# A change to a kernel

A Trainium2 kernel in Tile. Each change is traced through the code before it is run; then its result is given, and at the end why.

## The inputs

From the reference program:

~~~python
D_MODEL = 1024
BATCH = 1
SEQ = 1024
DEPTH = 1
DEC_BATCH = 8
DEC_SEQ = 8
PAST_LEN = 8192
PAGE_SIZE = 128
D_FF = 2816
POOL_WINDOWS = (2, 4, 8, 16)
N_POOL_GROUPS = 4
POOL_WIDTH = D_MODEL
POOL_GROUP = POOL_WIDTH // N_POOL_GROUPS
POOL_HIST = 16 - 1
SSD_EXPAND = 2
D_INNER = SSD_EXPAND * D_MODEL
SSD_HEAD_DIM = 64
N_SSD_HEADS = D_INNER // SSD_HEAD_DIM
N_SSD_GROUPS = 4
HEADS_PER_GROUP = N_SSD_HEADS // N_SSD_GROUPS
D_STATE = 128
CONV_WIDTH = 4
BC_DIM = N_SSD_GROUPS * D_STATE
CONV_DIM = D_INNER + 2 * BC_DIM
CHUNK = 128
N_BRANCHES = 2
IN_PROJ_DIM = POOL_WIDTH + D_INNER + CONV_DIM + N_SSD_HEADS + N_BRANCHES * D_MODEL
EPS = 1e-6
kernel_name = 'hybrid_pool_ssd_macaron_step'
~~~

The reference program's inputs, by name, type and shape:

~~~text
x_prompt: float32 [1, 1024, 1024]
x_sample: float32 [8, 8, 1024]
state_pool: float32 [1, 8, 15, 1024]
state_conv: float32 [1, 8, 3, 3072]
state_ssm: float32 [1, 8, 32, 64, 128]
norm_ffn1: float32 [1, 1024]
ffn1_w_in: float32 [1, 1024, 5632]
ffn1_w_out: float32 [1, 2816, 1024]
norm_mix: float32 [1, 1024]
w_in: float32 [1, 1024, 8224]
pool_w_group: float32 [1, 4, 256, 256]
pool_scale: float32 [1, 1024]
pool_w_out: float32 [1, 1024, 1024]
conv_w: float32 [1, 4, 3072]
conv_b: float32 [1, 3072]
dt_bias: float32 [1, 32]
a_log: float32 [1, 32]
d_skip: float32 [1, 32]
ssd_norm: float32 [1, 2048]
ssd_w_out: float32 [1, 2048, 1024]
w_o: float32 [1, 1024, 1024]
norm_ffn2: float32 [1, 1024]
ffn2_w_in: float32 [1, 1024, 5632]
ffn2_w_out: float32 [1, 2816, 1024]
norm_final: float32 [1024]
~~~

## The kernel

This version passes the check below. Parts that the changes do not touch are left out, as marked.

~~~python
from contextlib import ExitStack
import concourse.bass as bass
import concourse.tile as tile
from concourse import mybir
from concourse.masks import make_identity
from concourse._compat import with_exitstack
F32 = mybir.dt.float32
F32R = mybir.dt.float32r
I32 = mybir.dt.int32
AF = mybir.ActivationFunctionType
ALU = mybir.AluOpType
P = 128
D = 1024
KD = D // P
FF = 2816
NFF = FF // P
SEQ = 1024
NB, NT = 8, 8
NS = NB * NT
EPS = 1e-6
HIST = 15
CH = 128
NH, NG, HPG, HD, DS = 32, 4, 8, 64, 128
CONVD = 3072
OFF_U, OFF_Z, OFF_X, OFF_B, OFF_C = 0, 1024, 3072, 5120, 5632
OFF_DT, OFF_G0, OFF_G1 = 6144, 6176, 7200
HALVES = (0, 1)
NTOK = (512, 576)
PIECES = (((0, 512),), ((0, 288), (288, 576)), ((0, 256),), ((256, 576),))
HALF_OF = (0, 1, 1, 1)
NPAIR = (256, 288)
N_ACT, N_PAIR, N_BIG, N_PD = 42, 8, 3, 4
N_RAW, N_W = 6, 3
N_FX, N_S, N_PDF = 17, 4, 6
N_PLAIN, N_APART = (3, 2), 1
N_GATE = (6, 4)
PRODUCTS = (("1", 0), ("2", 1), ("6", 0), ("5", 2), ("7", 0), ("3", 2), ("4", 0))
N_FP = 4
STEP = (5.0, 3.8)
STEP_S = 1.0
POST, RIPE = 1.0, 3.0
GP = (1.5, 1.2)
HN_AT, HN_PACE, HN_R = 3.0, 3.0, 2.0
MP = 2.0
R_WAIT0 = 3.5
R_WAIT = 0.5
F_Y = 0.5
X1_AT = 4.0
T_AT, T_PACE = 2.0, 1.5
TURN_AT, CONST_AT = 60.0, 40.0
HP, HP_ST, HP_EV, HP_SC = 40, 0, 60, 80
SETS = (((0,), (1,), (2,), (3,)), ((0, 1), (2,), (3,)))
PART_AT, PART_W, PART_PACE = 20.0, 6.0, 3.0
NKK, NQ, NA = NFF // 2, 272, 32
# ... lines 55 to 60 left out
IN_PAIRS = "457"
RES2 = {2: (0, (4, 5, 6, 7)), 3: (0, (0, 1, 2, 3)), 4: (1, (0, 1, 2, 3)), 5: (1, (4, 5, 6, 7))}
X_AT, X_PACE, X_LAG, X_LAG_END = 2.0, 1.6, 6, 4
RES_PACE = 3.0
SUM_PACE = 1.5
# ... lines 66 to 75 left out
):
    nc = tc.nc
    V, S, T, G = nc.vector, nc.scalar, nc.tensor, nc.gpsimd
    dma = nc.sync.dma_start
    cp = ctx.enter_context(tc.tile_pool(name="const", bufs=1))
    sp = ctx.enter_context(tc.tile_pool(name="work", bufs=2))
    dp = ctx.enter_context(tc.tile_pool(name="dram", bufs=1, space=bass.MemoryType.DRAM))
    uid = [0]
    def nm(s):
        uid[0] += 1
        return f"{s}_{uid[0]}"
    def act(shape=(P, 576), dt=F32, name="a"):
        return sp.tile(list(shape), dt, tag="act", bufs=N_ACT, name=nm(name))
    def pair(n, name="hl"):
        t = sp.tile([P, 2, 576], F32R, tag="pair", bufs=N_PAIR, name=nm(name))
        return t[:, 0, :n], t[:, 1, :n], t
    stage = {}
    def open_stage(name, npd):
        st = ExitStack()
        stage["p"] = st.enter_context(tc.tile_pool(name=name, bufs=2))
        stage["ps"] = st.enter_context(tc.tile_pool(name=name + "_psum", bufs=8, space=bass.MemoryType.PSUM))
        stage["npd"], stage["name"] = npd, name
        return st
    def big(dt=F32, name="b"):
        return stage["p"].tile([P, 4, 576], dt, tag="big", bufs=N_BIG, name=nm(name))
    def small(shape, name="s", bufs=2, dt=F32, pool=None):
        return (pool or stage["p"]).tile(list(shape), dt, tag=name, bufs=bufs, name=nm(name))
    def fx(dt=F32, name="x"):
        if stage["name"] == "mix":
            return act((P, 576), dt, name)
        return stage["p"].tile([P, 592], dt, tag="fx", bufs=N_FX, name=nm(name))
    def psum(tag="ps", name="ps"):
        npd = stage["npd"]
        return stage["ps"].tile([P, 512], F32, tag=tag, bufs=npd if tag == "pd" else 8 - npd, name=nm(name))
    pe = [0.0]
    chains = []
    class Chain:
        def __init__(self, gen, delay):
            self.gen, self.due, self.done = gen, pe[0] + delay, False
        def step(self):
            try:
                self.due = pe[0] + (next(self.gen) or 0.0)
            except StopIteration:
                self.done = True
                chains.remove(self)
    def start(gen, delay=0.0):
        c = Chain(gen, delay)
        chains.append(c)
        return c
    def later(delay, fn):
        def g():
            fn()
            return
            yield
        return start(g(), delay)
    def hold_back(d):
        for c in chains:
            c.due += d
    def finish(c):
        while not c.done:
            c.step()
    def tick():
        while chains:
            c = min(chains, key=lambda q: q.due)
            if c.due > pe[0]:
                return
            c.step()
    def mm(out, lhsT, rhs, start=True, stop=True, free=False):
        T.matmul(out, lhsT, rhs, start=start, stop=stop, skip_group_check=free)
        pe[0] += max(out.free_size(), 64) / 2400.0 * (1 if rhs.dtype == F32R else 4)
    def tr(out, in_, idn):
        T.transpose(out, in_, idn)
        pe[0] += 0.107
    def const(shape, src, name):
        t = cp.tile(list(shape), F32, tag=name, name=name)
        nc.scalar.dma_start(t, src)
        return t
    ident = cp.tile([P, P], F32, tag="ident", name="ident")
    make_identity(nc, ident)
    ones = cp.tile([P, P], F32, tag="ones", name="ones")
    G.memset(ones, 1.0)
    mhalf = cp.tile([P, 8], F32, tag="mhalf", name="mhalf")
    G.memset(mhalf, -0.5)
    rows = []
    def row_vec(src1d, n):
        rows.append((src1d, n))
        return sum(r[1] for r in rows[:-1])
    i_g1 = row_vec(norm_ffn1[0], KD)
    nr0 = KD
    i_gm = row_vec(norm_mix[0], KD)
    i_g2 = row_vec(norm_ffn2[0], KD)
    i_ps = row_vec(pool_scale[0], KD)
    i_sn = row_vec(ssd_norm[0], 16)
    i_cb = row_vec(conv_b[0], 24)
    i_cw = [row_vec(conv_w[0, j], 24) for j in range(2)]
    nr1 = sum(r[1] for r in rows)
    i_cw += [row_vec(conv_w[0, j], 24) for j in range(2, 4)]
    nr = sum(r[1] for r in rows)
    cols = cp.tile([P, nr], F32, tag="cols", name="cols")
    def load_cols(lo_, hi_):
        rt = act((P, P), name="rows")
        at = 0
        for src, n in rows:
            if lo_ <= at < hi_:
                (dma if lo_ else nc.scalar.dma_start)(rt[at - lo_ : at - lo_ + n, :], src.rearrange("(k p) -> k p", p=P))
            at += n
        yield 8
        pt = psum("ps", "prow")
        tr(pt[:, : hi_ - lo_], rt[: hi_ - lo_, :], ident[: hi_ - lo_, : hi_ - lo_])
        V.tensor_copy(cols[:, lo_:hi_], pt[:, : hi_ - lo_])
    tri = cp.tile([P, P], F32, tag="tri", name="tri")
    strict = cp.tile([P, P], F32, tag="strict", name="strict")
    tri_s = cp.tile([NS, NS], F32, tag="tri_s", name="tri_s")
    strict_s = cp.tile([NS, NS], F32, tag="strict_s", name="strict_s")
    bsel = cp.tile([NS, NB], F32, tag="bsel", name="bsel")
    bsel3 = cp.tile([96, 4], F32, tag="bsel3", name="bsel3")
    invcnt = cp.tile([P, 16], F32, tag="invcnt", name="invcnt")
    dtb = cp.tile([NH, 1], F32, tag="dtb", name="dtb")
    Abc = cp.tile([P, NH], F32, tag="Abc", name="Abc")
    Dcol = cp.tile([P, 16], F32, tag="Dcol", name="Dcol")
    hp = [0]
    late = []
    def load_consts():
        yield from load_cols(nr0, nr1)
        yield from load_cols(nr1, nr)
        for t, src in ((tri, c_tri), (strict, c_strict), (tri_s, c_tri_s), (strict_s, c_strict_s), (bsel, c_bsel),
                       (invcnt, c_invcnt.partition_broadcast(P)), (dtb, dt_bias[0].rearrange("(h o) -> h o", o=1)),
                       (Abc, a_log[0].partition_broadcast(P))):
            hold(t, late[1][:1, 0, :1])
            dma(t, src)
        dsk = d_skip[0].rearrange("(q h) -> h q", h=2)
        for hh in range(2):
            hold(Dcol[hh * HD :], late[1][hh * HD : hh * HD + 1, 0, :1])
            dma(Dcol[hh * HD : (hh + 1) * HD, :], dsk[hh].partition_broadcast(HD))
        for i in range(3):
            hold(bsel3[i * 32 :], late[1][i * 32 : i * 32 + 1, 0, :1])
            dma(bsel3[i * 32 : (i + 1) * 32, :], c_bsel[0:32, 0:4])
        yield 12
        S.activation(Abc, Abc, AF.Exp)
        V.tensor_scalar_mul(Abc, Abc, -1.0)
    xspill = [[dp.tile([P, NTOK[h]], F32, tag=f"xs{h}_{m}", name=f"xspill{h}_{m}") for m in range(KD)] for h in HALVES]
    accd = [[dp.tile([P, NTOK[h]], F32, tag=f"ac{h}_{m}", name=f"accd{h}_{m}") for m in range(KD)] for h in HALVES]
    acs_d = [dp.tile([4, NH, CH], F32, tag=f"acsd{h}", name=f"acsd{h}") for h in HALVES]
    eac_d = [dp.tile([4, NH, CH], F32, tag=f"eacd{h}", name=f"eacd{h}") for h in HALVES]
    acs_sd = dp.tile([NH, NS], F32, tag="acssd", name="acssd")
    cd_sd = dp.tile([NH, NB], F32, tag="cdsd", name="cdsd")
    dtd_sd = dp.tile([NS, NH], F32, tag="dtdsd", name="dtdsd")
    def spill(name, n):
        return [[dp.tile([P, NTOK[h]], F32, tag=f"{name}{h}_{k}", name=f"{name}{h}_{k}") for k in range(n)] for h in HALVES]
    convd, zd, gd, dhd, dld = (spill(*a) for a in (("cv", 24), ("zd", 16), ("gd", 16), ("dh", KD), ("dl", KD)))
    xnd = [dp.tile([P, NTOK[0]], F32, tag=f"xn{k}", name=f"xnd{k}") for k in range(KD)]
    dtp = [dp.tile([P, 576], F32, tag=f"dtp{h}", name=f"dtp{h}") for h in HALVES]
    ahead = {}
    def hold(t, src):
        G.tensor_copy(t[:1, :1], src)
    def load_w(w, k0, nk, c0, ncol=P, behind=None, keep=False, pin=lambda i: i):
        if (k0, c0) in ahead:
            return ahead.pop((k0, c0))
        if (w.tensor.name, k0, c0) in parted:
            nth[0] += 1
            out = []
            for t, src in zip(("wh", "wl"), parted[w.tensor.name, k0, c0]):
                if nth[0] % 2:
                    o = sp.tile([P, 4 * P], F32, tag="wraw", bufs=N_RAW, name=nm(t)).bitcast(F32R)
                else:
                    o = sp.tile([P, 4 * P], F32R, tag=t, bufs=N_W, name=nm(t))
                o = o[:, : nk * P]
                dma(o.bitcast(F32), src)
                out.append(o.rearrange("p (k c) -> p k c", c=ncol))
            return tuple(out)
        raw, wh, wl = (sp.tile([P, 4 * P], d, tag=t, bufs=n, name=nm(t))[:, : nk * ncol]
                       for t, d, n in (("wraw", F32, N_RAW), ("wh", F32R, N_W), ("wl", F32R, N_W)))
        if behind is not None:
            hold(raw, behind)
        dma(raw.rearrange("p (k c) -> p k c", c=ncol),
            w[k0 * P : (k0 + nk) * P, c0 : c0 + ncol].rearrange("(k p) c -> p k c", p=P))
        with tc.high_priority(hp[0]):
            pin(S.activation(wh, raw, AF.Copy))
            pin(V.tensor_tensor(wl, raw, wh.bitcast(F32), op=ALU.subtract))
        if keep:
            to = [dp.tile([P, nk * P], F32, tag=nm("part"), name=nm("part")) for _ in range(2)]
            for a, b in zip(to, (wh, wl)):
                dma(a, b.bitcast(F32))
            parted[w.tensor.name, k0, c0] = to
        return wh.rearrange("p (k c) -> p k c", c=ncol), wl.rearrange("p (k c) -> p k c", c=ncol)
    parted, nth = {}, [0]
    def part(w, chunks, wait=PART_W, pace=PART_PACE):
        for k0, nk, c0 in chunks:
            t = fx(name="pr")[:, : nk * P]
            dma(t.rearrange("p (k c) -> p k c", c=P),
                w[k0 * P : (k0 + nk) * P, c0 : c0 + P].rearrange("(k p) c -> p k c", p=P))
            yield wait
            a = fx(F32R, "ph")[:, : nk * P]
            split(t, a, t.bitcast(F32R))
            yield 2.0
            to = [dp.tile([P, nk * P], F32, tag=nm("part"), name=nm("part")) for _ in range(2)]
            dma(to[0], a.bitcast(F32))
            dma(to[1], t)
            parted[w.tensor.name, k0, c0] = to
            yield max(pace - 2.0, 0.5)
    def products(out, Wh, Wl, kk, cs, xs, k, nk):
        for ps_, (W, lo_) in enumerate(((Wh, False), (Wh, True), (Wl, False))):
            for (h, fh, fl), pts in zip(xs, out):
                X = (fl if lo_ else fh)[k]
                for pt, (a, b) in zip(pts, PIECES[h]):
                    mm(pt[:, : b - a], W[:, kk, cs], X[:, a:b],
                       start=(k == 0 and ps_ == 0), stop=(k == nk - 1 and ps_ == 2))
    def banks(xs, tag, name):
        return [[psum(tag, name) for _ in PIECES[x[0]]] for x in xs]
    def dense(w, rk0, nk, c0, xs, tag="pd", name="pd", keep=False):
        out = banks(xs, tag, name)
        for kb in range(0, nk, 4):
            n4 = min(4, nk - kb)
            wh, wl = load_w(w, rk0 + kb, n4, c0, keep=keep and xs[0][0] == 0)
            for kk in range(n4):
                products(out, wh, wl, kk, slice(0, P), xs, kb + kk, nk)
                tick()
        return out
    def dense2(w, rk0, c0, xs, tags=("pd", "pd"), name="pd"):
        wh, wl = load_w(w, rk0, 2, c0, 2 * P)
        for j in range(2):
            out = banks(xs, tags[j], name)
            for k in range(2):
                products(out, wh, wl, k, slice(j * P, (j + 1) * P), xs, k, 2)
            yield out
            tick()
    def split(src, hi, lo, scale=1.0):
        S.activation(hi, src, AF.Identity, scale=scale)
        if isinstance(scale, float) and scale == 1.0:
            V.tensor_tensor(lo, src, hi.bitcast(F32), op=ALU.subtract)
        else:
            V.scalar_tensor_tensor(lo, src, scale, hi.bitcast(F32), op0=ALU.mult, op1=ALU.subtract)
    def rsqrt(r, ss):
        G.tensor_tensor(r, ss, mhalf[: ss.shape[0], : ss.shape[1]], op=ALU.pow)
    def along(out, r, i, n=P):
        tr(out, r[:n, i : i + 1].broadcast_to([n, P]), ident[:n, :n])
    def rstd(tiles, h, count, out, pace=1.0):
        N = NTOK[h]
# ... lines 314 to 325 left out
        pt = psum("ps", "pss")
# ... lines 327 to 349 left out
    def scaled(out, pts, h, r):
        for pt, (a, b) in zip(pts, PIECES[h]):
            V.tensor_tensor(out[:, a:b], pt[:, : b - a], r[:, a:b], op=ALU.mult)
    def func(out, pts, h, f, scale=1.0):
        for pt, (a, b) in zip(pts, PIECES[h]):
            S.activation(out[:, a:b], pt[:, : b - a], f, scale=scale)
    def wino_weights(w, ka, kb, nk, ca, cb, raws=None):
        if raws is None:
            raws = wino_raw(w, ka, kb, nk, ca, cb)
        a11, a12, a21, a22 = raws
        def add(a, b, op, name):
            t = stage["p"].tile([P, 4 * P], F32, tag="wsum", bufs=N_S, name=nm(name))[:, : nk * P]
            with tc.high_priority(hp[0]):
                G.tensor_tensor(t, a, b, op=op)
            return t
        def parts(a):
            wh, wl = (sp.tile([P, 4 * P], F32R, tag=t, bufs=N_W, name=nm(t))[:, : nk * P] for t in ("wh", "wl"))
            with tc.high_priority(hp[0]):
                S.activation(wh, a, AF.Copy)
                V.tensor_tensor(wl, a, wh.bitcast(F32), op=ALU.subtract)
            return wh.rearrange("p (k c) -> p k c", c=P), wl.rearrange("p (k c) -> p k c", c=P)
# ... lines 371 to 381 left out
    def wino_raw(w, ka, kb, nk, ca, cb):
        out = []
        for k0, c0 in ((ka, ca), (kb, ca), (ka, cb), (kb, cb)):
            raw = sp.tile([P, 4 * P], F32, tag="wraw", bufs=N_RAW, name=nm("wraw"))[:, : nk * P]
            dma(raw.rearrange("p (k c) -> p k c", c=P), w[k0 * P : (k0 + nk) * P, c0 : c0 + P].rearrange("(k p) c -> p k c", p=P))
            out.append(raw)
        return out
    def wino(weights, nk, xs, after, beside=True):
        banks = [[None] * 3 for _ in xs]
        for (p, b), (wh, wl) in zip(PRODUCTS, weights):
# ... lines 392 to 412 left out
    def combine(h, xn, hi, lo, hl, X, pace, gate=None):
# ... lines 414 to 421 left out
        def sub(out, a, b):
            if gate is None:
                G.tensor_tensor(out, a, b, op=ALU.subtract)
                return
            with tc.issue_after(gate):
                G.tensor_tensor(out, a, b, op=ALU.subtract)
        def put(src, p, a=None, b=None):
            both = None
            if a is None:
                t = act((P, 576), F32R, "X")
                a, b = t[:, f], t[:, s_]
                both = t[:, : 2 * n].rearrange("p (a b) -> p a b", a=2)
            S.activation(a, src, AF.Copy)
            V.tensor_tensor(b, src, a.bitcast(F32), op=ALU.subtract)
            X[p].append((a, b) if h else both)
# ... lines 437 to 454 left out
    def ffn_in(wi, ff, xs):
        out = {}
        def after0(p, i, bk):
            A, B, C = bk
# ... lines 459 to 465 left out
            def halves(o, x):
                G.tensor_tensor(o, x[:, f], x[:, s_], op=ALU.add)
# ... lines 468 to 472 left out
            elif p == "6":
                S.copy(v[:, : 2 * n], A)
                if len(xs) == 1:
                    tc.keep_in_program_order(S.activation(g[:, f], g[:, f], AF.Silu))
            elif p == "5":
                S.copy(t[:, : 2 * n], C)
# ... lines 479 to 491 left out
        def after(p, i, bk):
# ... lines 493 to 496 left out
            A, B, C = (b[:, :n] if b is not None else None for b in bk)
# ... lines 498 to 532 left out
        for pt, (a, b) in zip(pu, PIECES[h]):
# ... lines 534 to 537 left out
    def produced(ff, h, g, spilled=False):
        made[ff, h] = None if spilled else g
        kk, odd = divmod(ff, 2)
        if odd:
            if h == 1:
                dma(xq["5"][kk], g[:, NA : NA + 2 * NQ])
        elif h == 0:
            dma(xq["2"][kk][:, :512], g[:, :512])
        else:
            dma(xq["2"][kk][:, 512 : 512 + NA], g[:, :NA])
        if odd and all((2 * kk + i, q) in made for i in range(2) for q in HALVES):
            summing.append(start(sums(kk), SUM_PACE))
# ... lines 550 to 562 left out
        def both(p, out, x0, x1, y, op):
            G.tensor_tensor(out[:, a], x0[:, a], y[:, b0], op=op)
            G.tensor_tensor(out[:, s], x1[:, :NA], y[:, b1], op=op)
            late_.append((xq[p][kk], out[:, :n]))
        def keep():
            while len(late_) > 1:
                dma(*late_.pop(0))
# ... lines 570 to 594 left out
            def first(gen):
                for p in gen:
                    if p is None:
                        return
                    yield p
# ... lines 600 to 605 left out
    def ffn(wi, wo, prep, after, half=None, side=None, gate=None):
        def plain(x):
            for ff in range(N_PLAIN[x[0]]):
                ffn_in_plain(wi, ff, x)
        X = operands(prep, plain, gate)
# ... lines 611 to 622 left out
    def second_weights(wo, p, kp, n2, m0):
        raws = []
        for x, y in BLOCKS2[p]:
            raw = sp.tile([P, 4 * P], F32, tag="wraw", bufs=N_RAW, name=nm("wraw"))[:, : n2 * 2 * P]
# ... lines 627 to 630 left out
        with tc.high_priority(hp[0]):
            if len(raws) > 1:
                s = stage["p"].tile([P, 4 * P], F32, tag="wsum", bufs=N_S, name=nm("ws"))[:, : n2 * 2 * P]
# ... lines 634 to 637 left out
            if len(raws) > 1 or nth[0] % 5 < 3:
                wh, wl = (sp.tile([P, 4 * P], F32R, tag=t, bufs=N_W, name=nm(t))[:, : n2 * 2 * P] for t in ("wh", "wl"))
            else:
                wh, wl = (stage["p"].tile([P, 4 * P], F32R, tag="wsum", bufs=N_S, name=nm(t))[:, : n2 * 2 * P] for t in ("wh", "wl"))
            S.activation(wh, s, AF.Copy)
            V.tensor_tensor(wl, s, wh.bitcast(F32), op=ALU.subtract)
        return [t.rearrange("p (k c) -> p k c", c=2 * P) for t in (wh, wl)]
    def second(wo, after, half):
# ... lines 646 to 649 left out
            def part_x(t, a):
                S.activation(a[:, :n], t[:, :n], AF.Identity)
                V.tensor_tensor(t[:, :n].bitcast(F32R), t[:, :n], a[:, :n].bitcast(F32), op=ALU.subtract)
                X[p].append((a, t.bitcast(F32R)))
# ... lines 654 to 681 left out
        def add(pt, m, side, c, sign):
# ... lines 683 to 689 left out
            for h, at, of, w in to:
# ... lines 691 to 693 left out
                if new:
                    S.activation(o, pt[:, of : of + w], AF.Copy, scale=0.5 * sign)
                    continue
                V.scalar_tensor_tensor(o, pt[:, of : of + w], 0.5 * sign, o, op0=ALU.mult, op1=ALU.add)
        finish(start(fetch_x(ORDER2[0], range(NKK - 1), 0.0)))
        ahead = []
        for at, p in enumerate(ORDER2):
# ... lines 701 to 718 left out
                                xh, xl = X[p][kp + k]
                                for i, (w, x) in enumerate(((0, xh), (0, xl), (1, xh))):
                                    for c in range(2):
                                        mm(pts[j][c][:, :NQ], W[w][:, k, j * P : (j + 1) * P], x[:, c * NQ : (c + 1) * NQ],
                                           start=kp + k == 0 and i == 0, stop=kp + k == NKK - 1 and i == 2)
                                tick()
                    if at == 0 and m0 == 0 and run[0] == 2:
                        while summing:
                            finish(summing.pop())
                        finish(start(fetch_x(p, range(NKK - 1, NKK), 0.0)))
                with tc.high_priority(HP_EV):
                    for j in range(2):
                        for c in range(2):
                            for y, side, sign in INTO2[p]:
                                add(pts[j][c], 4 * y + m0 + j, side, c, sign)
            if at in RES2:
                finish(res)
            if p == "7":
                after(0, [C[m, 0] for m in range(KD)])
            if p == "3" and half:
                half(1, [C[m, 1] for m in range(KD)])
        after(1, [C[m, 1] for m in range(KD)])
    def rest(c, gen):
        finish(c)
        yield from gen
    xq = {p: [dp.tile([P, 2 * NQ], F32, tag=f"xq{p}_{k}", name=f"xq{p}_{k}") for k in range(NKK)] for p in ORDER2}
    hdram = [[dp.tile([P, NTOK[h]], F32, tag=f"hd{h}_{k}", name=f"hd{h}_{k}") for k in range(NFF)] for h in HALVES]
    def blocks_of(h):
        bl = [(x_prompt[0, (4 * h + i) * P : (4 * h + i + 1) * P, :], i * P, P) for i in range(4)]
        if h == 1:
            bl.append((x_sample.rearrange("b t d -> (b t) d"), 512, NS))
        return bl
    def load_x(h, out):
        N = NTOK[h]
        blocks = blocks_of(h)
        nb = len(blocks)
        ss = small((P, 4, 5), "xss", 2)
        if h == 1:
            G.memset(ss, 1.0)
        raws = []
        for src, _, c in blocks:
            raws.append([])
            for q in range(2):
                t = act((P, 512), name="xin")
                if h == 1:
                    hold(t, late[0][:1, 0, :1])
                dma(t[:c, :], src[:, q * 512 : (q + 1) * 512])
                raws[-1].append(t)
        late.append(ss)
        yield X1_AT if h else 0.2
        if h == 0:
            pts = [psum("pd" if k < 6 else "ps", "ptx") for k in range(KD)]
            for i in range(4):
                cut = slice(i, i + 1)
                for q in range(2):
                    junk = act((P, 512), name="junk")
                    S.activation(junk, raws[i][q], AF.Square, accum_out=ss[:, q, cut])
                V.tensor_tensor(ss[:, 2, cut], ss[:, 0, cut], ss[:, 1, cut], op=ALU.add)
                V.tensor_scalar(ss[:, 2, cut], ss[:, 2, cut], 1.0 / D, EPS, op0=ALU.mult, op1=ALU.add)
                rsqrt(ss[:, 3, cut], ss[:, 2, cut])
                dg = act((P, P), name="dg")
                V.tensor_scalar_mul(dg, ident, ss[:, 3, cut])
                for k in range(KD):
                    mm(pts[k][:, i * P : (i + 1) * P], raws[i][k // 4][:, (k % 4) * P : (k % 4 + 1) * P], dg)
                yield 0.5
            yield from leave_x(h, out, pts, None)
            return
        for i, (_, c0, c) in enumerate(blocks):
            for q in range(2):
                junk = act((P, 512), name="junk")
                S.activation(junk[:c], raws[i][q][:c], AF.Square, accum_out=ss[:c, q, i : i + 1])
            yield 0.5
        v = ss[:, 0, :nb]
        V.tensor_tensor(v, v, ss[:, 1, :nb], op=ALU.add)
        V.tensor_scalar(v, v, 1.0 / D, EPS, op0=ALU.mult, op1=ALU.add)
        rsqrt(ss[:, 2, :nb], v)
        yield 0.5
        dg = act((P, 576), name="dg")
        dg = [dg[:, i * P : i * P + b[2]] for i, b in enumerate(blocks)]
        for i, (_, c0, c) in enumerate(blocks):
            V.tensor_scalar_mul(dg[i][:c, :c], ident[:c, :c], ss[:c, 2, i : i + 1])
        pq = psum("ps", "pxs")
        for k in range(KD):
            mm(pq[:, k * NS : (k + 1) * NS], raws[4][k // 4][:NS, (k % 4) * P : (k % 4 + 1) * P], dg[4][:NS, :NS])
        def turned(k):
            pt = psum("ps", "ptx")
            for i in range(4):
                mm(pt[:, i * P : (i + 1) * P], raws[i][k // 4][:, (k % 4) * P : (k % 4 + 1) * P], dg[i])
            return pt
        yield from leave_x(h, out, turned, pq)
    def leave_x(h, out, pts, pq):
        N = NTOK[h]
        hi, lo, xn, hl = [None] * KD, [None] * KD, [None] * KD, [None] * KD
        for k in range(KD):
            pt = pts(k) if h else pts[k]
            x = fx(name="xn") if k >= 4 else act((P, 576), name="xn")
            a, b, both = (act((P, 576), F32R, "hi"), act((P, 576), F32R, "lo"), None) if h else pair(576)
            g = cols[:, i_g1 + k : i_g1 + k + 1]
            S.activation(x[:, :512], pt, AF.Copy, scale=g)
            if h == 0 and k % 2:
                S.activation(a[:, :512], pt, AF.Copy, scale=g)
            else:
                V.tensor_scalar_mul(a[:, :512], pt, g)
            if h == 1:
                ps_ = pq[:, k * NS : (k + 1) * NS]
                S.activation(x[:, 512:N], ps_, AF.Copy, scale=g)
                V.tensor_scalar_mul(a[:, 512:N], ps_, g)
            (G if k % 2 and h else V).tensor_tensor(b[:, :N], x[:, :N], a[:, :N].bitcast(F32), op=ALU.subtract)
            hi[k], lo[k], xn[k], hl[k] = a, b, x, both
            yield 0.9
        out.append((h, hi, lo, xn, hl))
    def turn_x(h):
        for q in range(2):
            x = [fx(name="xr") for _ in range(4)]
            for src, c0, c in blocks_of(h):
                t = fx(name="xin2")
                dma(t[:c, :512], src[:, q * 512 : (q + 1) * 512])
                yield 7.0
                pt = psum("ps", "ptr")
                for k in range(4):
                    tr(pt[:, k * P : k * P + c], t[:c, k * P : (k + 1) * P], ident[:c, :c])
                for k in range(4):
                    (V.tensor_copy if k % 2 else S.copy)(x[k][:, c0 : c0 + c], pt[:, k * P : k * P + c])
                yield 2.0
            for k in range(4):
                dma(xspill[h][q * 4 + k], x[k][:, : NTOK[h]])
    def norm_parts(xt, h, gi, out, pace=1.0, away=None, pace_r=None):
        N = NTOK[h]
        rr = []
        yield from rstd([t[:, :N] for t in xt], h, D, rr, pace_r or pace)
        hi, lo, xn, hl = [], [], [], []
        for k in range(KD):
            x = fx(name="xn") if k >= 4 and not away else act((P, 576), name="xn")
            a, b, both = (act((P, 576), F32R, "hi"), act((P, 576), F32R, "lo"), None) if h else pair(576)
            V.scalar_tensor_tensor(x[:, :N], xt[k][:, :N], cols[:, gi + k : gi + k + 1], rr[0], op0=ALU.mult, op1=ALU.mult)
            split(x[:, :N], a[:, :N], b[:, :N])
            hi.append(a)
            lo.append(b)
            xn.append(x)
            hl.append(both)
            yield pace
            if away:
                dma(away[k], x[:, :N])
        out.append((h, hi, lo, xn, hl))
    wi1 = ffn1_w_in[0]
    prep1m = [None, None]
    def after1(h, xt):
        o = []
        if h == 0:
            prep1m[0] = start(norm_parts(xt, 0, i_gm, o, HN_PACE, xnd, HN_R), HN_AT), o
        def away():
            for m in range(KD):
                dma(xspill[h][m], xt[m][:, : NTOK[h]])
                yield 2.0
        start(away(), 5.0)
        if h == 1:
            finish(prep1m[0][0])
            _, hi, lo, _, hl = prep1m[0][1][0]
            xn = [fx(name="xn") if k >= 4 else act((P, 576), name="xn") for k in range(KD)]
            for k in (0, 4, 1, 5, 2, 6, 3, 7):
                dma(xn[k][:, : NTOK[0]], xnd[k])
            prep1m[0][1][0] = (0, hi, lo, xn, hl)
            prep1m[1] = start(norm_parts(xt, 1, i_gm, o, 1.2), 0.5), o
    def mix_dt(h, xs):
        N = NTOK[h]
        nch = 4 + h
        n = nch * NH
        pd = dense(W, 0, KD, OFF_DT, xs, name="pdt")[0]
        dfm = fx(name="dfm")[:NH, :N]
        for pt, (a, b) in zip(pd, PIECES[h]):
            S.activation(dfm[:, a:b], pt[:NH, : b - a], AF.Identity, bias=dtb)
        def chain():
            yield 8
            pt = psum("ps", "pdtT")
            t1, t2, all_ = (fx(name="dt") for _ in range(3))
            x_ = t1[:, :160]
            if h == 1:
                G.memset(x_[:, 128:160], 0.0)
            for c in range(4):
                tr(pt[:, c * NH : (c + 1) * NH], dfm[:, c * P : (c + 1) * P], ident[:NH, :NH])
            if h == 1:
                tr(pt[:NS, 128:160], dfm[:, 512:576], ident[:NH, :NH])
            V.tensor_copy(x_[:, :128], pt[:, :128])
            if h == 1:
                V.tensor_copy(x_[:NS, 128:160], pt[:NS, 128:160])
            e, s, q, dA = t1[:, 160 : 160 + n], t1[:, 320 : 320 + n], t2[:, :n], t2[:, 160 : 160 + n]
            dt, acs, dtd, cd = all_[:, :n], all_[:, 160 : 160 + n], all_[:, 320:448], all_[:, 448:576]
            G.memset(all_[:, 128:160], 0.0)
            G.memset(all_[:, 288:320], 0.0)
            xx = x_[:, :n]
            S.activation(e, xx, AF.Abs)
            S.activation(e, e, AF.Exp, scale=-1.0)
            V.tensor_scalar_add(s, e, 2.0)
            V.reciprocal(s, s)
            V.tensor_tensor(s, s, e, op=ALU.mult)
# ... lines 914 to 956 left out
    uhist = cp.tile([P, KD, HIST], F32, tag="uhist", name="uhist")
    chist = cp.tile([P, 24, 3], F32, tag="chist", name="chist")
    W = w_in[0]
    BASE = {"c": OFF_X, "u": OFF_U, "z": OFF_Z, "g": OFF_G0}
    BEFORE = {"c": 3, "u": HIST, "z": 0, "g": 0}
    work, hists, poster, hurry = [], {}, [None], [False]
    def post(gen):
        work.append((pe[0] + RIPE, gen))
    def post_gate(h, i, x):
        S.activation(x, x, AF.Tanh, scale=0.5)
        dma(gd[h][i], x)
        yield POST
    def post_z(h, i, x):
        S.activation(x, x, AF.Silu)
        dma(zd[h][i], x)
        yield POST
    def post_conv(h, ct, raw, new):
        N = NTOK[h]
        t = fx(name="ct")
        parts = [(t[:, :512], lambda j: raw[:, j : j + 512])]
        if h == 1:
            raws = small((P, NB, 3 + NT), "crs", 2)
            G.tensor_copy(raws[:, :, :3], hists["c"][:, ct, :].rearrange("p (b r) -> p b r", r=3))
            G.tensor_copy(raws[:, :, 3:], new)
            parts.append((t[:, 512:576].rearrange("p (b t) -> p b t", t=NT), lambda j: raws[:, :, j : j + NT]))
        w = [cols[:, i_cw[j] + ct : i_cw[j] + ct + 1] for j in range(4)]
        for o, f in parts:
            S.activation(o, f(0), AF.Identity, bias=cols[:, i_cb + ct : i_cb + ct + 1], scale=w[0])
        yield POST
        for j in range(1, 4):
# ... lines 987 to 995 left out
    def post_u(h, k, raw, smp):
        N = NTOK[h]
# ... lines 998 to 1041 left out
    def done(kind, i, h, raw):
        H, N = BEFORE[kind], NTOK[h]
# ... lines 1044 to 1068 left out
    def ct0(i):
        return 16 + i % 4 if i >= 16 else i // 2
# ... lines 1071 to 1094 left out
    def proj_pair(kind, ia, ib, xs):
# ... lines 1096 to 1104 left out
            def turn():
                for q, i in enumerate((ia, ib)):
                    smp = fx(name="urs")[:, :552].rearrange("p (q b r) -> p q b r", q=3, b=NB)
                    smp = [smp[:, q_] for q_ in range(3)]
                    pt = psum("ps", "puh")
                    tr(pt[:, :120], t[:120, q * P : (q + 1) * P], ident[:120, :120])
                    S.copy(smp[0][:, :, :HIST], pt[:, :120].rearrange("p (b r) -> p b r", r=HIST))
                    hists["u", i] = smp
            later(6.0, turn)
        def after(p, i, bk):
            h = xs[i][0]
            n = NPAIR[h]
            f, s_ = slice(0, n), slice(n, 2 * n)
            if p == "1":
                new = act if len(xs) == 1 else fx
                out[i] = {"a": new(name="ra"), "b": new(name="rb")}
            o = out[i]
            a, b = o["a"], o["b"]
            af, as_, bf, bs = a[:, H : H + n], a[:, H + n : H + 2 * n], b[:, H : H + n], b[:, H + n : H + 2 * n]
            A, B, C = bk
            with tc.high_priority(HP):
                leave(p, h, n, o, af, as_, bf, bs, A, B, C)
            if p == "3":
                done(kind, ia, h, a)
            elif p == "4":
                done(kind, ib, h, b)
        def leave(p, h, n, o, af, as_, bf, bs, *bk):
            A, B, C = (x[:, :n] if x is not None else None for x in bk)
            if p == "1":
                S.copy(af, A)
            elif p == "2":
                V.tensor_tensor(af, B, af, op=ALU.add)
            elif p == "6":
                S.copy(as_, A)
            elif p == "5":
                S.copy(bs, C)
            elif p == "7":
                V.tensor_tensor(bs, A, bs, op=ALU.add)
            elif p == "3":
                V.tensor_tensor(as_, C, as_, op=ALU.add)
            else:
                S.copy(bf, A)
        wino(wino_weights(W, 0, 4, 4, c0 + ia * P, c0 + ib * P), 4, xs, after, beside=False)
    def in_proj(prep):
        dts = []
        def plain(x):
            h = x[0]
            dts.append(mix_dt(h, [x]))
            for i in range(N_GATE[h]):
                pg = dense(W, 0, KD, OFF_G0 + i * P, [x], name="pg0")[0]
                t = fx(name="t0")
                func(t, pg, h, AF.Tanh, 0.5)
                dma(gd[h][i], t[:, : NTOK[h]])
        X = operands(prep, plain)
        both = [(h, X[h]) for h in HALVES]
        last = [False]
        def worker():
            while work or not last[0]:
                if work and (last[0] or hurry[0] or work[0][0] <= pe[0]):
                    yield from work.pop(0)[1]
                else:
                    yield 1.0
        c = poster[0] = start(worker())
        post(sample_hist())
        split_so = start(part(ssd_w_out[0], so_chunks, 5.0, 5.0), 2.0)
        for i in range(N_GATE[0], 16, 2):
            proj_pair("g", i, i + 1, both)
        for g in range(NG):
            for kind, ia, ib in (("c", 16 + g, 20 + g), ("c", 4 * g, 4 * g + 1), ("c", 4 * g + 2, 4 * g + 3),
                                 ("u", 2 * g, 2 * g + 1), ("z", 4 * g, 4 * g + 1), ("z", 4 * g + 2, 4 * g + 3)):
                proj_pair(kind, ia, ib, both)
        ahead_d = [{}, {}]
        for h, k in ((0, 0), (0, 1), (1, 0), (1, 1), (0, 2), (0, 3)):
            ahead_d[h][k] = load_d(h, k)
        for i in range(N_GATE[1], N_GATE[0], 2):
            proj_pair("g", i, i + 1, both[1:])
        last[0] = True
        for c_ in dts + [split_so, c]:
            finish(c_)
        dma(new_pool_s[0, :, 0:7, :], state_pool[0, :, 8:HIST, :])
        return ahead_d
    def load_d(h, k):
        out = []
        for src in (dhd, dld):
            t = act((P, NTOK[h]), F32R, "d")
            dma(t.bitcast(F32), src[h][k])
            out.append(t)
        return out
    st = open_stage("ffn1", N_PDF)
    finish(start(load_cols(0, nr0)))
    prep1 = [(start(load_x(h, o)), o) for h, o in ((0, []), (1, []))]
    prep1[0][0].step()
    first_w = load_w(wi1, 0, 4, 0)
    for _ in range(4):
        prep1[0][0].step()
    ahead[0, 0] = first_w
    for kb in (0, 4):
        for c0 in (FF,) if kb == 0 else (0, FF):
            ahead[kb, c0] = load_w(wi1, kb, 4, c0, behind=late[0][:1, 0, :1] if kb else None,
                                pin=tc.keep_in_program_order)
    prep1[1][0].step()
    def turn():
        for h in HALVES:
            yield from turn_x(h)
    start(turn(), TURN_AT)
    start(load_consts(), CONST_AT)
    hp[0] = HP
    so_chunks = [(g * 4, 4, m * P) for g in range(NG) for m in range(KD)]
    def side():
        yield from part(ffn2_w_in[0], [(kb, 4, c0 + ff * P) for ff in range(N_PLAIN[0]) for kb in (0, 4) for c0 in (0, FF)])
        yield from part(w_o[0], [(kb, 4, m * P) for m in range(KD) for kb in (0, 4)])
    ffn(wi1, ffn1_w_out[0], prep1, after1, side=side(), gate=late[0][:1, 3, 4:5])
    ahead_d = in_proj(prep1m)
    st.close()
    st = open_stage("mix", N_PD)
    hstate = [None] * NG
    wg = pool_w_group[0]
    def reload(h):
        t = []
        for m in range(KD):
            x_ = act((P, NTOK[h]), name="xr")
            dma(x_, xspill[h][m])
            t.append(x_)
        return t
    def pool_branch():
        f = [([None] * KD, [None] * KD) for h in HALVES]
        d = ahead_d
        def fetch_d(gi):
            for h in HALVES:
                for k in (2 * gi, 2 * gi + 1):
                    if k not in d[h]:
                        d[h][k] = load_d(h, k)
        fetch_d(0)
        for gi in range(4):
            if gi < 3:
                fetch_d(gi + 1)
            wh, wl = load_w(wg[gi], 0, 2, 0, 2 * P)
            xs = [(h, *zip(*(d[h].pop(k) for k in (2 * gi, 2 * gi + 1)))) for h in HALVES]
            for j in range(2):
                m = gi * 2 + j
                for h, dh, dl in xs:
                    pg = banks([(h, dh, dl)], "pd", "pgm")
                    for k in range(2):
                        products(pg, wh, wl, k, slice(j * P, (j + 1) * P), [(h, dh, dl)], k, 2)
                    if h == 0 and m < N_FP:
                        fh, fl, _ = pair(NTOK[0], "fhl")
                    else:
                        fh, fl = act((P, NTOK[h]), F32R, "fh"), act((P, NTOK[h]), F32R, "fl")
                    f[h][0][m], f[h][1][m] = fh, fl
                    for pt, (a, b) in zip(pg[0], PIECES[h]):
                        split(pt[:, : b - a], fh[:, a:b], fl[:, a:b], cols[:, i_ps + m : i_ps + m + 1])
                    tick()
        for m in range(KD):
            ts = []
            for h in HALVES:
                ts.append(act((P, NTOK[h]), name="t0"))
                dma(ts[h], gd[h][m])
            out = [banks([(h,)], "pd", "pbp")[0] for h in HALVES]
            for kb in (0, 4):
                wh, wl = load_w(pool_w_out[0], kb, 4, m * P)
                for h in HALVES:
                    for kk in range(4):
                        products([out[h]], wh, wl, kk, slice(0, P), [(h, *f[h])], kb + kk, KD)
                        tick()
            for h in HALVES:
                with tc.high_priority(HP_EV):
                    for pt, (a, b) in zip(out[h], PIECES[h]):
                        V.scalar_tensor_tensor(ts[h][:, a:b], ts[h][:, a:b], 1.0, pt[:, : b - a], op0=ALU.add, op1=ALU.mult)
                dma(accd[h][m], ts[h])
    def spread(Bf, xs4):
        out = []
        for i in range(2):
            tok = slice(512 + 32 * i, 544 + 32 * i)
            xr = act((P, 5, 96), name="xr")
            S.copy(xr[:, :4, :].rearrange("p j (r t) -> p j r t", r=3), xs4[:, :, tok].unsqueeze(2).broadcast_to([P, 4, 3, 32]))
            S.copy(xr[:, 4, :].rearrange("p (r t) -> p r t", r=3), Bf[:, tok].unsqueeze(1).broadcast_to([P, 3, 32]))
            out.append(xr)
        return out
    def sample_part(g, i, xr, dtd3):
        px, pb = psum("ps", "px3"), psum("ps", "pb3")
        for j in range(4):
            tr(px[:96, j * P : (j + 1) * P], xr[:, j, :], ident)
        tr(pb[:96, :P], xr[:, 4, :], ident)
        xd, X3 = act((P, 512), name="xd3")[:96], act((P, 512), F32R, "X3")[:96]
        V.tensor_tensor(xd.rearrange("p (h d) -> p h d", d=HD), px[:96, :].rearrange("p (h d) -> p h d", d=HD),
                        dtd3[:, i, g * HPG : (g + 1) * HPG].unsqueeze(2).broadcast_to([96, HPG, HD]), op=ALU.mult)
        S.activation(X3, xd, AF.Copy)
        V.tensor_tensor(X3[32:64], xd[32:64], X3[32:64].bitcast(F32), op=ALU.subtract)
        B3 = small((96, P), "B3", 1, F32R)
        S.activation(B3, pb[:96, :P], AF.Copy)
        V.tensor_tensor(B3[64:96], pb[64:96, :P], B3[64:96].bitcast(F32), op=ALU.subtract)
        bb = act((P, 4, P), F32R, "bblk")[:96]
# ... lines 1297 to 1299 left out
    def ssd_a(h, g, c, Bf, Cf, xs4, dts, h0s):
        dt, acs, dtd, cd, cdp = dts
        smp = c == 4
        L = NS if smp else CH
# ... lines 1304 to 1356 left out
        for q, ab in enumerate(abs_):
# ... lines 1358 to 1361 left out
            for i in range(hq):
                S.activation(ab[:L, i, :], ab[:L, i, :], AF.Relu, bias=acs[:L, hc + q * hq + i : hc + q * hq + i + 1], scale=-1.0)
            S.activation(ab[:L], ab[:L], AF.Exp, scale=-1.0)
            V.tensor_tensor(ab[:L], ab[:L], cbm[:L, :L].unsqueeze(1).broadcast_to([L, hq, L]), op=ALU.mult)
        return abs_, xp, xd, ea, btok, L, tok
    UNITS = [(pr, bh) for bh in range(2) for pr in range(4)]
    def load_state(g, u):
        gp = g * 4 + u[0]
        t = act((P, 4, P), name="h0")
        dma(t, state_ssm[0, u[1] * 4 : u[1] * 4 + 4, 2 * gp : 2 * gp + 2].rearrange("b h p n -> (h p) b n"))
        return t
    def ssd_b(h, g, c, a, hold, Cf, y4, dts, h0s):
# ... lines 1374 to 1380 left out
        if smp:
            units = UNITS
            def turn(h0):
                pt = psum("ps", "ph0T")
                for b in range(4):
                    tr(pt[:, b * P : (b + 1) * P], h0[:, b, :], ident)
                hT = act((P, 4, P), name="h0T")
                S.copy(hT.rearrange("p b n -> p (b n)"), pt)
                return hT
            hTs = {}
            yield STEP_S
            for i, (pr, bh) in enumerate(units):
# ... lines 1393 to 1396 left out
                for b in range(4):
                    S.activation(h0[:, b, :], h0[:, b, :], AF.Copy, scale=cdp[0][:, gp, bh * 4 + b : bh * 4 + b + 1])
                yield STEP_S
                pn = psum("ps", "pnew")
# ... lines 1401 to 1424 left out
        py = psum("ps", "pyd")
# ... lines 1426 to 1486 left out
    def gating(h, g, y4, zs, out):
        N = NTOK[h]
# ... lines 1489 to 1506 left out
    def fetch(h, g):
        N = NTOK[h]
        Bf, Cf = (small((P, 576), "bc", 4)[:, :N] for _ in range(2))
        xs4 = big(name="xs4")
        dma(Bf, convd[h][16 + g])
        dma(Cf, convd[h][20 + g])
        for j in range(4):
            dma(xs4[:, j, :N], convd[h][4 * g + j])
        return Bf, Cf, xs4
# ... lines 1516 to 1530 left out
    def scan():
        todo = [(h, g) for h in HALVES for g in range(NG)]
        dts = [fetch_dts(0)]
        cur = fetch(*todo[0])
        for i, (h, g) in enumerate(todo):
            if (h, g) == (0, 1):
                dts.append(fetch_dts(1))
            nxt = fetch(*todo[i + 1]) if i + 1 < len(todo) else None
            yn, zs = [], []
            yield from ssd_group(h, g, *cur, dts[h], zs)
            gated[h, g] = start(gating(h, g, cur[2], zs, yn), GP[1]), yn
            cur = nxt
    cs = start(scan())
    cs.step()
    def scanned(h, g):
        while (h, g) not in gated:
            cs.step()
        finish(gated[h, g][0])
        return gated[h, g][1][0]
    def ynorm(h, gs):
        ys = [scanned(h, g) for g in gs]
        return h, sum((y[1] for y in ys), []), sum((y[2] for y in ys), [])
# ... lines 1553 to 1565 left out
    def merge(h, gs, acc):
        N = NTOK[h]
        t1 = [None] * KD
        merged = [0]
        def head():
            for m in range(KD):
                t1[m], ac = act((P, N), name="t1"), act((P, N), name="ac")
                dma(t1[m], gd[h][KD + m])
                dma(ac, accd[h][m])
                yield MP
                V.scalar_tensor_tensor(acc[m], t1[m], 1.0, acc[m], op0=ALU.add, op1=ALU.mult)
                G.tensor_tensor(acc[m], acc[m], ac, op=ALU.add)
                merged[0] += 1
# ... lines 1579 to 1595 left out
    def out_proj(h, mh, ml):
        N = NTOK[h]
# ... lines 1598 to 1633 left out
    finish(c)
    prep2.append(((lambda o: (start(norm_parts(x1, 1, i_g2, o, 0.5), 0.5), o)))([]))
    nfb = []
    prompt = [(h, y_prompt[0, (4 * h + i) * P : (4 * h + i + 1) * P, :], i * P, P) for h in HALVES for i in range(4)]
    sample = (1, y_sample.rearrange("b t d -> (b t) d"), 512, NS)
    parts = (prompt[:4], prompt[4:] + [sample])
    def turn_out(g, q, i, tag="ps"):
        h, _, c0, n = parts[g][i]
        pt = psum(tag, "ptf")
        for k in range(4):
            tr(pt[:n, k * P : (k + 1) * P], xf[g][q * 4 + k][:, c0 : c0 + n], ident)
        junk, t = fx(name="junk")[:, :512], act((P, 512), name="xtok")
        S.activation(junk[:n], pt[:n], AF.Square, accum_out=fss[g][:n, q, i : i + 1])
        V.tensor_tensor(t[:n], pt[:n], nfb[q][:n], op=ALU.mult)
        heads[g].append(t)
    def final_head(g):
        if not nfb:
            for q in range(2):
                nfb.append(act((P, 512), name="nfb"))
                dma(nfb[q], norm_final[q * 512 : (q + 1) * 512].partition_broadcast(P))
        fss.append(small((P, 4, 6), "fss", 2, pool=sp))
        if g == 1:
            G.memset(fss[g], 1.0)
        yield 1.0
        for i in range(len(parts[g])):
            turn_out(g, 0, i)
            yield 0.7 if g else 1.5
    def final(g):
# ... lines 1662 to 1672 left out
        for i, (_, dst, c0, n) in enumerate(parts[g]):
            for q in range(2):
                t = heads[g][q * nb + i]
                if (2 * i + q) % 5 < 2:
                    S.activation(t[:n], t[:n], AF.Copy, scale=ss[:n, 2, i : i + 1])
                else:
                    V.tensor_scalar_mul(t[:n], t[:n], ss[:n, 2, i : i + 1])
# ... lines 1680 to 1686 left out
    def half2(g, xt):
        finish(fin[-1])
        xf.append(xt)
        fin.append(start(final_head(g)))
    def after2(g, xt):
        if g == 0:
            def whole():
                xf.append(xt)
                yield from final_head(0)
                yield from final(0)
            fin.append(start(whole(), 2.0))
            return
        finish(fin[-1])
        fin.append(start(final(g)))
# ... lines 1701 to 1704 left out
_INS = ['x_prompt', 'x_sample', 'state_pool', 'state_conv', 'state_ssm', 'norm_ffn1', 'ffn1_w_in',
# ... lines 1706 to 1708 left out
_OUTS = [((1, 1024, 1024), 'float32'), ((8, 8, 1024), 'float32'), ((1, 1, 15, 1024), 'float32'),
         ((1, 1, 3, 3072), 'float32'), ((1, 1, 32, 64, 128), 'float32'), ((1, 8, 15, 1024), 'float32'),
         ((1, 8, 3, 3072), 'float32'), ((1, 8, 32, 64, 128), 'float32')]
def _constants():
    import numpy as np
    i = np.arange(128)
    tri = (i[:, None] <= i[None, :]).astype(np.float32)
    strict = (i[:, None] > i[None, :]).astype(np.float32)
    j = np.arange(64)
    same = j[:, None] // 8 == j[None, :] // 8
    tri_s = (same & (j[:, None] <= j[None, :])).astype(np.float32)
    strict_s = (same & (j[:, None] > j[None, :])).astype(np.float32)
    bsel = (j[:, None] // 8 == np.arange(8)[None, :]).astype(np.float32)
    inv = (1.0 / np.arange(1, 17)).astype(np.float32)
    return {"tri": tri, "strict": strict, "tri_s": tri_s, "strict_s": strict_s, "bsel": bsel, "invcnt": inv}
def kernel(**inputs):
    import numpy as _np
    import concourse.bacc as _bacc
    import concourse.tile as _tile
    from concourse import mybir as _mybir
    from concourse.bass_utils import run_bass_kernel_spmd as _run
    nc = _bacc.Bacc("TRN2", target_bir_lowering=False, num_devices=1)
    arrays, args = {}, []
    named = [(n, _np.ascontiguousarray(inputs[n])) for n in _INS] + list(_constants().items())
    for name, a in named:
        arrays[f"in_{name}_dram"] = a
        args.append(nc.dram_tensor(f"in_{name}_dram", a.shape, _mybir.dt.from_np(a.dtype), kind="ExternalInput").ap())
    for i, (shape, dtype) in enumerate(_OUTS):
        dt = _mybir.dt.from_np(_np.dtype(dtype))
        args.append(nc.dram_tensor(f"out_{i}_dram", shape, dt, kind="ExternalOutput").ap())
# ... lines 1739 to 1743 left out
~~~

## The check

Each version is built for the chip and then run in the instruction-level simulator with its race detector on. The run must end, and the outputs must be finite and agree with the reference within bounds. A version can fail by a data race, a semaphore race, a deadlock, NaN or inf, wrong values, a read of memory that it has not written, or a refusal by the build. The simulator fills memory that was never written with NaN and refuses most reads of bytes that still belong to an earlier tile. Tile gives a tile its slot at its first write; tiles of one tag take their slots in the order in which the code first writes them, while other ready work may be reordered; a deadlock over slots is found when the kernel is built.

## Change 1, to the kernel above

~~~diff
--- before.py
+++ after.py
@@ -194,7 +194,7 @@
     Abc = cp.tile([P, NH], F32, tag="Abc", name="Abc")
     Dcol = cp.tile([P, 16], F32, tag="Dcol", name="Dcol")
     hp = [0]
-    late = []
+    late, pinned = [], []
     def load_consts():
         yield from load_cols(nr0, nr1)
         yield from load_cols(nr1, nr)
@@ -808,17 +808,24 @@
         yield from leave_x(h, out, turned, pq)
     def leave_x(h, out, pts, pq):
         N = NTOK[h]
+        def pin_w4(ins):
+            for w in pinned:
+                if w.ins.engine == ins.ins.engine:
+                    tc.add_manual_dep(ins.ins, w.ins.name, mybir.DependencyInfo(
+                        mybir.DependencyClass.NoSync, mybir.DependencyReason.DATA), reason="keep_in_program_order")
+            return ins
         hi, lo, xn, hl = [None] * KD, [None] * KD, [None] * KD, [None] * KD
         for k in range(KD):
             pt = pts(k) if h else pts[k]
             x = fx(name="xn") if k >= 4 else act((P, 576), name="xn")
             a, b, both = (act((P, 576), F32R, "hi"), act((P, 576), F32R, "lo"), None) if h else pair(576)
             g = cols[:, i_g1 + k : i_g1 + k + 1]
-            S.activation(x[:, :512], pt, AF.Copy, scale=g)
+            pin = (lambda i: i) if h or k != 4 else pin_w4
+            pin(S.activation(x[:, :512], pt, AF.Copy, scale=g))
             if h == 0 and k % 2:
                 S.activation(a[:, :512], pt, AF.Copy, scale=g)
             else:
-                V.tensor_scalar_mul(a[:, :512], pt, g)
+                pin(V.tensor_scalar_mul(a[:, :512], pt, g))
             if h == 1:
                 ps_ = pq[:, k * NS : (k + 1) * NS]
                 S.activation(x[:, 512:N], ps_, AF.Copy, scale=g)
@@ -1201,7 +1208,7 @@
     for kb in (0, 4):
         for c0 in (FF,) if kb == 0 else (0, FF):
             ahead[kb, c0] = load_w(wi1, kb, 4, c0, behind=late[0][:1, 0, :1] if kb else None,
-                                pin=tc.keep_in_program_order)
+                                pin=lambda i: pinned.append(tc.keep_in_program_order(i)))
     prep1[1][0].step()
     def turn():
         for h in HALVES:
~~~

### Trace

**Step 1. The diff in order.**
- Hunk 1: `late = []` becomes `late, pinned = [], []`, a Python list only.
- Hunk 2: `leave_x` gains `pin_w4`. For `h == 0` and `k == 4` it wraps `S.activation(x[:, :512], pt, ...)` and `V.tensor_scalar_mul(a[:, :512], pt, g)`. Tags read or written: `pd` (pt), `cols` (g), `fx` (x), `pair` (a). No operand changes.
- Hunk 3: the three ahead loads use `pin=lambda i: pinned.append(tc.keep_in_program_order(i))`. It touches the conversions of tags `wraw`, `wh` and `wl`.

No shape, DMA, bank index or buffer count changes.

**Step 2. Is `pinned` filled before it is read?** `prep1` is created and `prep1[0][0].step()` runs `load_x(0)` to `yield 0.2`. Then `first_w` is loaded without a pin. `for _ in range(4)` runs i = 0, 1, 2, 3, each ending at `yield 0.5`. The generator therefore stops after i = 3, before `yield from leave_x`. The three ahead loads come next: (0, FF), (4, 0), (4, FF). Each pins one S and one V instruction, so `pinned` holds six entries when `leave_x` begins inside `ffn`. Filtering by engine leaves three for S and three for V.

**Step 3. Are the Python values usable?** The new lambda returns None, but `load_w` discards the result of `pin(...)` on both lines. In `leave_x` the results are discarded too. `k == 4` is even, so the `else` arm with the pinned V instruction is taken. `mybir` is imported. What `tc.keep_in_program_order` returns is not visible. If it returned None, `w.ins` would raise during the build. The old code passed it where the default is `lambda i: i`, which hints at a returned instruction but does not settle it. This stays a residual risk.

**Step 4. Which way does the edge point?** The call is `add_manual_dep(ins.ins, w.ins.name, ...)` with class NoSync. The described form of `issue_after` draws the edge from the later traced instruction to the given one. So the k = 4 instruction is issued after the three weight conversions of its own engine. The edge carries no semaphore and needs none, because no data passes along it. The data edges (pt from PE, g from `cols`) are recorded separately from the operands.

**Step 5. Can the edge close a cycle through `wh` and `wl`?** `N_W = 3`. Tile 1 is `first_w`, tile 2 is (0, FF), tile 3 is (4, 0) and tile 4 is (4, FF). Tile 4 needs a slot released by tile 1, so by the matmuls that read `first_w`. The new chain is: k = 4 evacuation, after tile 4's conversion, after the matmuls of `first_w`. The question is whether those matmuls need anything from k = 4 or later.

`first_w` covers k0 = 0, nk = 4, which is contraction blocks 0 to 3. Their moving operands are `hi[0..3]` and `lo[0..3]`. Those are written at trips 0 to 3 of `leave_x`, where `pin` is the identity. Trip 0: x by S, a by V, b by V. Trip 3: x and a by S, b by V. None carries a new edge, and V and S can issue them ahead of tile 4's conversion.

**Step 6. Would the old pins have blocked those trips?** If a pinned instruction forced every later traced instruction on its engine behind it, trips 0 to 3 would already sit behind tile 4 while tile 4 waits for their matmuls. Tile 4 over three slots is arithmetic of the printed lines, so the old version would deadlock. The pin must be narrower. The new edges target those same instructions and leave trips 0 to 3 free.

**Step 7. PSUM slots for the matmuls of `first_w`.** Stage `ffn1` has `npd = 6`, so `pd` has 6 slots and `ps` has 2. The `pts` list takes `pd` for k = 0..5 and `ps` for k = 6, 7, so all 8 banks are held. A `first_w` product needs an output bank. `dense` and `dense2` default to `pd`, and `PIECES[0]` has one piece. One `pd` bank for g and one for u can take the banks of ptx 0 and 1, free after trips 0 and 1. Trip 4 is not needed.

Suppose the product used `ps`: it would wait for trip 6, whose `fx` tile follows trip 4's in tag order, and a cycle would form. The body of `ffn_in_plain` is left out, so its tag is not shown. The printed defaults point to `pd`.

**Step 8. Other tags held behind trip 4.** `fx`: x of k = 4 is the first visible `fx` tile; k = 5..7 come behind it and none feeds the `first_w` products. `pair` has 8 slots for k = 0..7; tile 4 is first written by the pinned V instruction and tiles 0 to 3 are already placed. `act` up to trip 3: 1 row tile, 8 `xin`, 8 `junk`, 4 `dg`, 10 `xin` for h = 1, 4 `xn`, which is 35 of 42. That placement needs no release from trip 4.

**Step 9. Can the weights themselves wait for trip 4?** Tiles 3 and 4 are held by `G.tensor_copy(raw[:1, :1], late[0][:1, 0, :1])`. That element of `ss` is written by the `Square` with `accum_out` for i = 0, q = 0, long before `leave_x`. `wraw` has 6 slots and only 4 are used. The DMA of each raw waits for the hold, the conversion for the DMA. Nothing here comes from trip 4.

**Step 10. Engine queues and hazards.** The Trainium skill's PSUM page says the ScalarE and VectorE queues are strict FIFO. After the change both reach k = 4 only after tile 4's conversion, whose wait is met by PE. PE at that point needs only earlier S and V entries, so the queues drain. The transposed data of k = 4 stays in its bank longer, and Tile's release of ptx 4 still waits for its readers. The S and V reads of that one bank remain ordered by the bank tracking. Values are unchanged: same operands, same scale, same split.

**Step 11. Weighing.** The riskiest new element is the path from k = 4 through the fourth `wh`/`wl` pair to the matmuls of `first_w`. It is closed by `first_w = load_w(wi1, 0, 4, 0)`, which reads blocks 0 to 3 only, together with the `pd` default for outputs. The ranked residual risks are a deadlock if the unseen `ffn_in_plain` takes `ps` banks, then a build error over the helper's return value. The printed lines support neither, so the forecast is a pass with delayed evacuation as its only effect.

Verdict before the run: it passes the check (chance of passing: 75 in 100).

### Result

The version passed the check.

## Why change 1 passed

A near version deadlocked:

~~~text
DeadlockException: Deadlock detected!
Tile wh_42_523 (needed by I-527, InstActivation from kernel.py::253) is waiting for a slot of tag 'wh' of pool 'work' (bufs=3); all of that tag's slots are held by wh_13_428, wh_36_510, wh_39_516.
Tile wraw_155_942 (needed by I-945, InstDMACopy from kernel.py::250) is waiting for a slot of tag 'wraw' of pool 'work' (bufs=6); all of that tag's slots are held by wraw_124_814, wraw_127_820, wraw_143_894, wraw_146_900, wraw_152_936, wraw_41_522.
If the tiles on a line above must be live at the same time, raise bufs= for their tag or give some of them another tag.
  line 1740, in kernel: with _tile.TileContext(nc) as tc:
~~~

From that version to this one:

~~~diff
--- before.py
+++ after.py
@@ -195,5 +195,5 @@
     Dcol = cp.tile([P, 16], F32, tag="Dcol", name="Dcol")
     hp = [0]
-    late = []
+    late, pinned = [], []
     def load_consts():
         yield from load_cols(nr0, nr1)
@@ -809,4 +809,10 @@
     def leave_x(h, out, pts, pq):
         N = NTOK[h]
+        def pin_w4(ins):
+            for w in pinned:
+                if w.ins.engine == ins.ins.engine:
+                    tc.add_manual_dep(ins.ins, w.ins.name, mybir.DependencyInfo(
+                        mybir.DependencyClass.NoSync, mybir.DependencyReason.DATA), reason="keep_in_program_order")
+            return ins
         hi, lo, xn, hl = [None] * KD, [None] * KD, [None] * KD, [None] * KD
         for k in range(KD):
@@ -815,5 +821,5 @@
             a, b, both = (act((P, 576), F32R, "hi"), act((P, 576), F32R, "lo"), None) if h else pair(576)
             g = cols[:, i_g1 + k : i_g1 + k + 1]
-            pin = (lambda i: i) if h or k else tc.keep_in_program_order
+            pin = (lambda i: i) if h or k != 4 else pin_w4
             pin(S.activation(x[:, :512], pt, AF.Copy, scale=g))
             if h == 0 and k % 2:
@@ -1203,5 +1209,5 @@
         for c0 in (FF,) if kb == 0 else (0, FF):
             ahead[kb, c0] = load_w(wi1, kb, 4, c0, behind=late[0][:1, 0, :1] if kb else None,
-                                pin=tc.keep_in_program_order)
+                                pin=lambda i: pinned.append(tc.keep_in_program_order(i)))
     prep1[1][0].step()
     def turn():
~~~

`first_w = load_w(wi1, 0, 4, 0)` and the three ahead loads make four `wh`/`wl` pairs, while `N_W` is 3. The fourth conversion must therefore wait until the matmuls that read `first_w` release its slots. Those matmuls read contraction blocks 0 to 3, whose `hi` and `lo` are written in trips 0 to 3 of `leave_x`.

In this version `pin = (lambda i: i) if h or k != 4 else pin_w4` puts trip 4, and not trips 0 to 3, behind the pinned conversions. Trips 0 to 3 stay free, the matmuls run, and the fourth pair gets its slot.

The near version had `if h or k else tc.keep_in_program_order`, which pinned trip 0 of half 0. The conversions were pinned earlier in program order, so trip 0 waited for the fourth one. That one needed the `first_w` matmuls, which needed trip 0.

The message fits: `wh_42_523`, needed by activation I-527, waits on `wh_13_428`, `wh_36_510` and `wh_39_516`. These are likely `first_w` and the next two loads. `wraw_41_522`, likely the raw tile of the stalled conversion, stays held and appears in the second line.

The rule that decides the case is that an added order must not put a producer behind an instruction whose slot that producer's readers must free. It comes from the code's counts and the message.

The trace in hindsight. The forecast was right. Step 5 decided it: four pairs over `N_W = 3`, with `first_w` reading only blocks 0 to 3. Step 6 inferred that a pinned instruction does not force every later traced instruction on its engine behind it, and the pass fits that.

The six pinned entries, the 35 `act` tiles and the `pd`/`ps` counts of 6 and 2 recount correctly. Step 7 rested on the left-out body of `ffn_in_plain`, and step 3 on a helper whose return value is not printed. The pass settles that the build meets neither a slot cycle nor an error from `w.ins`. It shows nothing about timing on a chip, which was not run.

To carry over. When an ordering edge places an operand's producer behind a preloaded weight conversion, count the weight tiles against their `bufs`, and check that the matmuls which must free the slot need nothing from the delayed instruction.
